# One layer: mLSTM and dilated attention, gated merge, feed-forward network

A Trainium2 kernel in Tile, and a series of changes to it. Each change is traced through the code, then its result is given.

The kernel normalises 1024 tokens, projects them with TensorE matmuls on operands split into a high and a low part, and runs an mLSTM and three groups of sliding-window attention with dilations. For each group, `attn_unit` stores queries and keys in DRAM sorted by token residue, and `attn_core` scores blocks in PSUM, adds a bias slice `bt` read from `R_d`, takes the exponential with the row maximum removed, and multiplies by the values. `attn_rows` and `attn_combine` turn the maxima `nm` and sums `ll` into weights per token, and `attn_sum` adds the three groups into `yb_d`, which `merge_b` projects. The gated merge, the output projection, the feed-forward part and the final norm follow. SBUF and PSUM tiles come from tagged slots, and the waits between engines follow from the reads and writes of each tile.

## The inputs

The reference program's inputs, by name, type and shape:

~~~text
x: float32 [1, 1024, 1024]
norm_mix_g: float32 [1, 1024]
w_in: float32 [1, 1024, 10760]
b_gate_if: float32 [1, 8]
conv_w: float32 [1, 4, 2048]
conv_b: float32 [1, 2048]
mlstm_norm_g: float32 [1, 1024]
w_proj_a: float32 [1, 1024, 1024]
w_proj_b: float32 [1, 512, 1024]
w_out: float32 [1, 1024, 1024]
norm_ffn_g: float32 [1, 1024]
w_gate: float32 [1, 1024, 2816]
w_up: float32 [1, 1024, 2816]
w_down: float32 [1, 2816, 1024]
rel_bias: float32 [32, 24]
norm_final_g: float32 [1024]
~~~

## The kernel

This version passes the check below. Parts that the changes do not touch are left out, as marked.

~~~python
import math
from contextlib import ExitStack
import numpy as np
import concourse.bass as bass
import concourse.tile as tile
from concourse import mybir
from concourse._compat import with_exitstack
F32 = mybir.dt.float32
F32R = mybir.dt.float32r
I32 = mybir.dt.int32
AF = mybir.ActivationFunctionType
ALU = mybir.AluOpType
AX = mybir.AxisListType
PSUM = bass.MemoryType.PSUM
DRAM = bass.MemoryType.DRAM
P = 128
S = 1024
D = 1024
NT = S // P
KD = D // P
D_FF = 2816
EPS = 1e-6
NEG = -1e30
C_QM, C_KM, C_VM, C_IF, C_O = 0, 1024, 2048, 3072, 3080
C_QA, C_KA, C_VA, C_GA, C_GB = 4104, 5640, 7176, 8712, 9736
NH = 4
DH = 256
DIL = (1, 4, 8)
def f(ap):
    return ap.bitcast(F32)
@with_exitstack
def layer_kernel(ctx, tc, x, norm_mix_g, w_in, b_gate_if, conv_w, conv_b, mlstm_norm_g,
                 w_proj_a, w_proj_b, w_out, norm_ffn_g, w_gate, w_up, w_down, rel_bias,
                 norm_final_g, cst, oh, out):
    nc = tc.nc
    ACT, DVE, POOL, PE, SP = nc.scalar, nc.vector, nc.gpsimd, nc.tensor, nc.sync
    cp = ctx.enter_context(tc.tile_pool(name="cp", bufs=1))
    sb = ctx.enter_context(tc.tile_pool(name="sb", bufs=1))
    ps = ctx.enter_context(tc.tile_pool(name="ps", bufs=1, space=PSUM))
    dr = ctx.enter_context(tc.tile_pool(name="dr", bufs=1, space=DRAM))
    SBT = dict(raw=2, whi=3, wlo=3, h=16, t=12, sm=2, u=4, e=2, c=6, s=3, pt=2, bias=1, num=1, st=2)
    PST = dict(mm=3, S=2, PT=2, PV=1)
    cnt = [0]
    def T(tag, shape, dt=F32):
        cnt[0] += 1
        return sb.tile(list(shape), dt, tag=tag, bufs=SBT[tag], name=f"{tag}{cnt[0]}")
    def PS(tag, shape=(P, 512)):
        cnt[0] += 1
        return ps.tile(list(shape), F32, tag=tag, bufs=PST[tag], name=f"p{tag}{cnt[0]}")
    def C(name, shape, dt=F32):
        return cp.tile(list(shape), dt, tag=name, name=name)
    def small(n):
        cnt[0] += 1
        return cp.tile([P, n], F32, tag="small", bufs=24, name=f"small{cnt[0]}")
    cs = C("cs", (P, 2, P))
    ident, dneg = cs[:, 0, :], cs[:, 1, :]
    ACT.dma_start(cs, cst[:, 0:2 * P].rearrange("p (a b) -> p a b", b=P))
    x_t = [T("t", (P, D)) for t in range(NT)]
    def load_x(t):
        SP.dma_start(x_t[t], x[t * P:(t + 1) * P, :])
# ... lines 61 to 73 left out
    load_x(1)
    def raw_piece(src, r0, nk, c0, ncol, tag="raw"):
        raw = T(tag, (P, nk, ncol))
        with tc.high_priority():
            SP.dma_start(raw, src[r0:r0 + nk * P, c0:c0 + ncol].rearrange("(k p) c -> p k c", p=P))
        return raw
    def split(dh, dl, src):
        with tc.high_priority():
            ACT.activation(dh, src, AF.Copy)
            POOL.tensor_tensor(dl, src, f(dh), op=ALU.subtract)
# ... lines 84 to 100 left out
    def inv_rms(dst, ssq, tag):
        n = dst.shape[-1]
        v, t1 = small(n), small(n)
        ACT.activation(t1, ssq, AF.Sqrt, bias=eps_c, scale=1.0 / D)
        DVE.tensor_scalar(v, ssq, 1.0 / D, EPS, op0=ALU.mult, op1=ALU.add)
        DVE.reciprocal(dst, t1)
        DVE.tensor_tensor(t1, dst, dst, op=ALU.mult)
        DVE.scalar_tensor_tensor(t1, t1, -0.5, v, op0=ALU.mult, op1=ALU.mult)
        DVE.scalar_tensor_tensor(dst, t1, 1.5, dst, op0=ALU.add, op1=ALU.mult)
    def sum_sq(ssq, xt):
        ACT.activation(T("sm", (P, D)), xt, AF.Square, accum_out=ssq)
# ... lines 112 to 134 left out
    x_t = None
    def w_tiles(src, r0, K, c0):
        res = [(T("whi", (P, K, P), F32R), T("wlo", (P, K, P), F32R)) for _ in range(2)]
        for p in range(0, K, 4):
            raw = raw_piece(src, r0 + p * P, 4, c0, 256)
            for m in range(2):
                split(res[m][0][:, p:p + 4, :], res[m][1][:, p:p + 4, :], raw[:, :, m * P:(m + 1) * P])
        return res
    def gemm_w(src, r0, K, c0, mov, evac):
        wt = w_tiles(src, r0, K, c0)
        for m, n in ((m, n) for m in range(2) for n in range(2)):
            wh, wl = wt[m]
            p = PS("mm")
            sl = slice(n * 512, (n + 1) * 512)
            for k in range(K):
                mh, ml = mov[k]
                PE.matmul(p, wh[:, k, :], mh[:, sl], start=(k == 0), stop=False)
                PE.matmul(p, wh[:, k, :], ml[:, sl], start=False, stop=False)
                PE.matmul(p, wl[:, k, :], mh[:, sl], start=False, stop=(k == K - 1))
            evac(m, n, p)
    def gemm_h(src, r0, c0, ncol, K, stat, evac, raws=None, ts=range(NT), tags=(("whi", "wlo"),) * 2, quick=False):
        pieces = []
        for kp in range(0, K, 4):
# ... lines 158 to 176 left out
        def __init__(self, lo_eng):
            self.lo_eng, self.t = lo_eng, {}
        def alloc(self, tag, *names):
            for nme in names:
                for k2 in range(2):
                    self.t[nme, k2] = (T(tag, (P, 2, 512), F32R), T(tag, (P, 2, 512), F32R))
        def put(self, name, k, src):
            hi, lo = (t_[:, k % 2, :] for t_ in self.t[name, k // 2])
            ACT.activation(hi, src, AF.Copy)
            self.lo_eng(name).tensor_tensor(lo, src, f(hi), op=ALU.subtract)
        def get(self, name):
            return [tuple(t_[:, k % 2, :] for t_ in self.t[name, k // 2]) for k in range(4)]
    PRODS = (("P1", "A11", "B11"), ("P7", "S3", "T3"), ("P6", "S2", "T2"), ("P5", "S1", "T1"),
             ("P2", "A12", "B21"), ("P4", "A22", "T4"), ("P3", "S4", "B22"))
    def w7(src, c0, done):
        r0, r1 = raw_piece(src, 0, 4, c0, 256), raw_piece(src, 4 * P, 4, c0, 256)
        a11, a21, a12, a22 = r0[:, :, :P], r0[:, :, P:], r1[:, :, :P], r1[:, :, P:]
# ... lines 194 to 201 left out
    def w_forms(full, names):
        ops = {}
        for i in range(0, len(names), 2):
            two = names[i:i + 2]
            wh, wl = (T(tg, (P, len(two), 4, P), F32R) for tg in ("whi", "wlo"))
            for j, nme in enumerate(two):
                split(wh[:, j], wl[:, j], full[nme])
                ops[nme] = (wh[:, j], wl[:, j])
        return ops
    def run_s(ops, name, B, bank, start):
        fa, fb = next(pr[1:] for pr in PRODS if pr[0] == name)
        wh, wl = ops[fa]
        for k in range(4):
            bh, bl = B[fb][k]
            PE.matmul(bank, wh[:, k, :], bh, start=start and k == 0, stop=False, skip_group_check=True)
            PE.matmul(bank, wh[:, k, :], bl, start=False, stop=False, skip_group_check=True)
            PE.matmul(bank, wl[:, k, :], bh, start=False, stop=k == 3, skip_group_check=True)
    def gemm_s_front(src, c0, B, evac, utag):
        raw = T("raw", (P, KD, P))
        SP.dma_start(raw, src[:, c0:c0 + P].rearrange("(k p) c -> p k c", p=P))
        ops = w_forms(dict(A11=raw[:, 0:4, :], A12=raw[:, 4:8, :]), ["A11", "A12"])
        ba, u1 = PS("mm"), T(utag, (P, 512))
        run_s(ops, "P1", B, ba, True)
        ACT.activation(u1, ba, AF.Copy)
        run_s(ops, "P2", B, ba, False)
        evac(0, 0, ba, None)
        return u1
    def gemm_s(src, c0, B, evac, bk=("mm",) * 4, u1=None):
        front = u1 is not None
        ops = w7(src, c0, ("A11", "A12") if front else ())
        ba, bc, u2, u3 = PS(bk[0]), PS(bk[1]), T("u", (P, 512)), T("u", (P, 512))
        if not front:
            run_s(ops, "P1", B, ba, True)
            u1 = T("u", (P, 512))
            with tc.high_priority():
                ACT.activation(u1, ba, AF.Copy)
        run_s(ops, "P7", B, bc, True)
        run_s(ops, "P6", B, ba, front)
        with tc.high_priority():
            if front:
                DVE.tensor_tensor(u2, u1, ba, op=ALU.add)
            else:
                ACT.activation(u2, ba, AF.Copy)
            DVE.tensor_tensor(u3, u2, bc, op=ALU.add)
        bd = PS(bk[2])
        run_s(ops, "P5", B, bd, True)
        evac(1, 1, bd, u3)
        if not front:
            bx = PS(bk[3])
            run_s(ops, "P2", B, bx, True)
            evac(0, 0, bx, u1)
        run_s(ops, "P4", B, bc, False)
        evac(1, 0, bc, u2)
        run_s(ops, "P3", B, bd, False)
        evac(0, 1, bd, u2)
    def natural(t):
        return slice(t * P, (t + 1) * P)
    RC = P // 8 + 7
    R_d = dr.tile([3, 8, RC, 384], F32, name="R_d", tag="R_d")
    def bias_rows():
        rb = C("rb", (33, 24))
        DVE.memset(rb, 1.0)
        SP.dma_start(rb[0:32, :], rel_bias)
        for g in range(3):
            oh_s = T("s", (33, 384))
            SP.dma_start(oh_s, oh[:, g * 384:(g + 1) * 384])
            pr = PS("PV")
            PE.matmul(pr[:8, :384], rb[:, g * 8:(g + 1) * 8], oh_s, start=True, stop=True)
            rs_ = T("s", (8, 384))
            ACT.activation(rs_, pr[:8, :384], AF.Copy)
            SP.dma_start(R_d[g], rs_[:, None, :].to_broadcast([8, RC, 384]))
    def perm_views(g, ap_nat, n):
        d = DIL[g]
        return ap_nat if d == 1 else ap_nat.rearrange("p (n r) -> p r n", r=d)
    def perm_dst(g, tile_, n):
        d = DIL[g]
        if d == 1:
            return tile_[:, n * 512:(n + 1) * 512]
        w = 512 // d
        return tile_.rearrange("p (r n) -> p r n", r=d)[:, :, n * w:(n + 1) * w]
    def nat_view(g, tile_, half):
        d = DIL[g]
        if d == 1:
            return tile_[:, half * 512:(half + 1) * 512]
        return tile_.rearrange("p (n r) -> p r n", r=d)[:, half * d // 2:(half + 1) * d // 2, :]
    def perm_cols(g, ap512):
        d = DIL[g]
        return ap512 if d == 1 else ap512.rearrange("p (r n) -> p r n", r=d // 2)
    def key_tokens(g):
        d = DIL[g]
        if d == 1:
            return natural
        per = S // d // P
        def tok(t):
            r, nb = divmod(t, per)
            return slice(r + d * nb * P, r + d * nb * P + d * (P - 1) + 1, d)
        return tok
    def key_blocks(g, qt):
        if g == 0:
            return [qt - 1, qt] if qt else [qt]
        if g == 1:
            return [qt - 1, qt] if qt % 2 else [qt]
        return [qt]
    nums_d = [[dr.tile([P, S], F32, name=f"num_d{g}{i}", tag=f"num_d{g}{i}") for i in range(4)] for g in range(3)]
    ml_d = dr.tile([2, 3, 8, S], F32, name="ml_d", tag="ml_d")
    c_d = dr.tile([3, 8, S], F32, name="c_d", tag="c_d")
    def h_stat(toks):
        return lambda k, t: (hT[k][0][:, toks(t)], hT[k][1][:, toks(t)])
    va_d = {(Pi, g): dr.tile([S, 256], F32, name=f"va_d{Pi}{g}", tag=f"va_d{Pi}{g}") for Pi in range(2) for g in range(3)}
    vm_d = [dr.tile([P, NT, DH], F32, name=f"vm_d{h}", tag=f"vm_d{h}") for h in range(NH)]
    ifp, bif = C("ifp", (P, NT, 8)), C("bif", (P, 8))
    def mlstm_v(h):
        vd = vm_d[h]
        nco = 264 if h == NH - 1 else 256
        st = [None]
        def ev_v(t, p):
            if t % 2 == 0:
                st[0] = T("u", (P, 2, DH))
            DVE.tensor_copy(st[0][:, t % 2, :], p[:, 0:DH])
            if h == NH - 1:
                DVE.tensor_tensor(ifp[:, t, :], p[:, DH:DH + 8], bif, op=ALU.add)
            if t % 2:
                SP.dma_start(vd[:, t - 1:t + 1, :], st[0])
        gemm_h(w_in, 0, C_VM + h * DH, nco, KD, h_stat(natural), ev_v, raw0 if h == NH - 1 else None,
               tags=(("whi", "wlo"), ("whi", "wlo") if h == NH - 1 else ("num", "sm")))
    def w7v(src, c0):
        def pieces(r0, cc, tag):
            if tag == "raw":
                raw = raw_piece(src, r0, 4, cc, 256)
                return [raw[:, 0:2, :], raw[:, 2:4, :]]
            return [raw_piece(src, r0 + 2 * P * i, 2, cc, 256, tag) for i in range(2)]
# ... lines 333 to 336 left out
        def form(src_):
            wh, wl = T("whi", (P, 4, 256), F32R), T("wlo", (P, 4, 256), F32R)
            for i in range(2):
                split(wh[:, 2 * i:2 * i + 2, :], wl[:, 2 * i:2 * i + 2, :], src_[i])
            return wh, wl
# ... lines 342 to 352 left out
    def gemm_sv(ops, stat, evac):
        prods = dict((n_, (a_, b_)) for n_, a_, b_ in PRODS)
        def banks(tag):
            return [PS(tg, (P, 2, 256)) for tg in ("mm", tag)]
        def run(name, bk, start):
            wh, wl = ops[prods[name][0]]
            for j in range(4):
                o = bk[j // 2][:, j % 2, :]
                for k in range(4):
                    sh, sl = stat(prods[name][1], k, j)
                    PE.matmul(o, sh, wh[:, k, :], start=start and j % 2 == 0 and k == 0, stop=False, skip_group_check=True)
                    PE.matmul(o, sh, wl[:, k, :], start=False, stop=False, skip_group_check=True)
                    PE.matmul(o, sl, wh[:, k, :], start=False, stop=k == 3, skip_group_check=True)
        def us():
            return [T(tg, (P, 2, 256)) for tg in ("s", "pt")]
# ... lines 368 to 380 left out
        bd = banks("PT")
        run("P5", bd, True)
        for i in range(2):
            evac(1, 1, i, bd[i], u3[i])
        bx = banks("PT")
        run("P2", bx, True)
        for i in range(2):
            evac(0, 0, i, bx[i], u1[i])
# ... lines 389 to 394 left out
    def v_stat(name, k, j):
        return tuple(t_[:, j * P:(j + 1) * P] for t_ in Bq[name][k])
    def attn_v(g):
        def ev(m, n, jp, p, add):
            t_ = T("u", (P, 2, 256))
            DVE.tensor_tensor(t_, p, add, op=ALU.add)
            r0 = (4 * n + 2 * jp) * P
            SP.dma_start(va_d[m, g][r0:r0 + 2 * P, :].rearrange("(j p) c -> p j c", p=P), t_)
        gemm_sv(w7v(w_in, C_VA + g * 512), v_stat, ev)
    def mlstm_v2(h):
        def ev(m, n, jp, p, add):
            t_ = T("u", (P, 2, DH))
            DVE.tensor_tensor(t_, p, add, op=ALU.add)
            SP.dma_start(vm_d[h + m][:, 4 * n + 2 * jp:4 * n + 2 * jp + 2, :], t_)
        gemm_sv(w7v(w_in, C_VM + h * DH), v_stat, ev)
    def attn_unit(c0, g, name):
        qd = dr.tile([2, P, S], F32, name=name, tag=name)
        def ev(m, n, p, add):
            t_ = T("e", (P, 512))
            d = DIL[g]
            with tc.high_priority():
                if d == 1:
                    DVE.tensor_tensor(t_, p, add, op=ALU.add)
                    SP.dma_start(qd[m, :, n * 512:(n + 1) * 512], t_)
                else:
                    tv = t_.rearrange("p (r n) -> p r n", r=d)
                    DVE.tensor_tensor(tv, perm_views(g, p, n), perm_views(g, add, n), op=ALU.add)
                    SP.dma_start(perm_dst(g, qd[m], n), tv)
        gemm_s(w_in, c0, Bq, ev)
        return qd
    def mlstm_unit(c0, name):
        qd = dr.tile([2, P, S], F32, name=name, tag=name)
        def ev(m, n, p, add):
            t_ = T("e", (P, 512))
            with tc.high_priority():
                DVE.tensor_tensor(t_, p, add, op=ALU.add)
                SP.dma_start(qd[m, :, n * 512:(n + 1) * 512], t_)
        gemm_s(w_in, c0, Bq, ev)
        return qd
    def attn_core(Pi, g, hp, qd, kd, nm, ll):
        h0 = 4 * Pi + 2 * hp
        bt = T("bias", (P, 2, 256))
        for a in range(2):
            SP.dma_start(bt[:, a, :], bass.AP(tensor=R_d.tensor, offset=R_d.offset + (g * 8 + h0 + a) * RC * 384 + 127,
                                              ap=[[384 - 8, P // 8], [384 - 1, 8], [1, 256]]))
        nq = 4 if g == 2 else 2
        pv = None
        num = T("num", (P, S))
        for q0 in range(0, NT, nq):
            if q0 % 4 == 0:
                kt0 = key_blocks(g, q0)[0]
                nk = q0 + 4 - kt0
                qT, kT, vt = T("c", (P, 512)), T("c", (P, nk * P)), T("c", (P, nk, P))
                SP.dma_start(qT, qd[hp, :, q0 * P:q0 * P + 512])
                SP.dma_start(kT, kd[hp, :, kt0 * P:(kt0 + nk) * P])
                d, vd = DIL[g], va_d[Pi, g][:, hp * P:(hp + 1) * P]
                if g == 0:
                    SP.dma_start(vt, vd[kt0 * P:(kt0 + nk) * P, :].rearrange("(b p) c -> p b c", p=P))
                elif g == 1:
                    for r in range(2):
                        SP.dma_start(vt[:, 2 * r:2 * r + 2, :], vd.rearrange("(b p d) c -> d p b c", d=d, p=P)[kt0 // 2 + r])
                else:
                    SP.dma_start(vt, vd.rearrange("(p d) c -> p d c", d=d)[:, kt0:kt0 + nk, :])
            blocks = [[(qt, b) for b in key_blocks(g, qt)] for qt in range(q0, q0 + nq)]
            width = sum(len(b) for b in blocks) * P
            sps = [PS("S") for _ in range(2)]
            o = 0
            for bl in blocks:
                qt, b0 = bl[0]
                w = len(bl) * P
                for a in range(2):
                    PE.matmul(sps[a][:, o:o + w], qT[a * 64:(a + 1) * 64, qt % 4 * P:(qt % 4 + 1) * P],
                              kT[a * 64:(a + 1) * 64, (b0 - kt0) * P:(b0 - kt0) * P + w], start=True, stop=True)
                o += w
            if q0 % 4 == 0:
                pv = PS("PV")
            pTs = []
            for a in range(2):
                c = h0 + a
                sp = sps[a]
                s = T("s", (P, 512))
                lens = [len(b) for b in blocks]
                if len(set(lens)) == 1:
                    w = lens[0] * P
                    sv = s[:, :width].rearrange("p (q w) -> p q w", w=w)
                    DVE.scalar_tensor_tensor(sv, sp[:, :width].rearrange("p (q w) -> p q w", w=w), 0.125,
                                             bt[:, a, None, 256 - w:].to_broadcast([P, nq, w]), op0=ALU.mult, op1=ALU.add)
                    DVE.tensor_reduce(nm[:, q0:q0 + nq, c:c + 1], sv, axis=AX.X, op=ALU.max, negate=True)
                else:
                    o = 0
                    for bl in blocks:
                        w = len(bl) * P
                        DVE.scalar_tensor_tensor(s[:, o:o + w], sp[:, o:o + w], 0.125, bt[:, a, 256 - w:], op0=ALU.mult, op1=ALU.add)
                        DVE.tensor_reduce(nm[:, bl[0][0], c:c + 1], s[:, o:o + w], axis=AX.X, op=ALU.max, negate=True)
                        o += w
                o = 0
                for bl in blocks:
                    qt, w = bl[0][0], len(bl) * P
                    ACT.activation(s[:, o:o + w], s[:, o:o + w], AF.Exp, bias=nm[:, qt, c:c + 1],
                                   accum_out=ll[:, qt, c:c + 1])
                    o += w
                tp = PS("PT")
                for i in range(width // P):
                    PE.transpose(tp[:, i * P:(i + 1) * P], s[:, i * P:(i + 1) * P], ident)
                pT = T("pt", (P, 512))
                DVE.tensor_copy(pT[:, :width], tp[:, :width])
                pTs.append(pT)
            i = 0
            for bl in blocks:
                o = (bl[0][0] % 4) * P
                for j, (qt, b) in enumerate(bl):
                    for a in range(2):
                        PE.matmul(pv[a * 64:(a + 1) * 64, o:o + P], vt[:, b - kt0, a * 64:(a + 1) * 64],
                                  pTs[a][:, i * P:(i + 1) * P], start=(j == 0), stop=(j == len(bl) - 1))
                    i += 1
            if (q0 + nq) % 4 == 0:
                half = (q0 + nq) // 4 - 1
                DVE.tensor_copy(nat_view(g, num, half), perm_cols(g, pv))
        SP.dma_start(nums_d[g][2 * Pi + hp], num)
    def attn_rows(g, nm, ll):
        d = DIL[g]
        w = 512 // d
        for i, src in enumerate((nm, ll)):
            rows = [T("s", (8, 512)) for _ in range(2)]
            for half in range(2):
                pr = PS("S")
                for j in range(4):
                    PE.transpose(pr[:8, j * P:(j + 1) * P], src[:, half * 4 + j, :], ident)
                if d == 1:
                    DVE.tensor_copy(rows[half], pr[:8, :])
                else:
                    pv_ = pr.rearrange("p (r n) -> p r n", r=d // 2)
                    for n in range(2):
                        dv = rows[n].rearrange("p (n r) -> p r n", r=d)
                        DVE.tensor_copy(dv[:, half * d // 2:(half + 1) * d // 2, :], pv_[:8, :, n * w:(n + 1) * w])
            for n in range(2):
                SP.dma_start(ml_d[i, g, :, n * 512:(n + 1) * 512], rows[n])
    def attn_combine():
        R1, R2 = C("cmb0", (P, 3, 64)), C("cmb1", (P, 3, 64))
        mn, den = T("pt", (P, 64)), T("pt", (P, 64))
        for i, R in enumerate((R1, R2)):
            SP.dma_start(R, bass.AP(tensor=ml_d.tensor, offset=ml_d.offset + i * 24 * S, ap=[[64, P], [8 * S, 3], [1, 64]]))
        DVE.tensor_tensor(mn, R1[:, 0, :], R1[:, 1, :], op=ALU.min)
        DVE.tensor_tensor(mn, mn, R1[:, 2, :], op=ALU.min)
        DVE.tensor_tensor(R1, mn[:, None, :].to_broadcast([P, 3, 64]), R1, op=ALU.subtract)
        ACT.activation(R1, R1, AF.Exp)
        DVE.tensor_tensor(R2, R1, R2, op=ALU.mult)
        DVE.tensor_tensor(den, R2[:, 0, :], R2[:, 1, :], op=ALU.add)
        DVE.tensor_tensor(den, den, R2[:, 2, :], op=ALU.add)
        DVE.reciprocal(den, den)
        DVE.tensor_tensor(R1, R1, den[:, None, :].to_broadcast([P, 3, 64]), op=ALU.mult)
        SP.dma_start(bass.AP(tensor=c_d.tensor, offset=c_d.offset, ap=[[64, P], [8 * S, 3], [1, 64]]), R1)
    yb_d = [dr.tile([P, S], F32, name=f"yb_d{i}", tag=f"yb_d{i}") for i in range(4)]
    def attn_sum(i):
        for n in range(2):
            sl = slice(n * 512, (n + 1) * 512)
            acc = None
            for g in range(3):
                cb, nu = T("c", (P, 512)), T("c", (P, 512))
                base = c_d[g, 2 * i]
                for a in range(2):
                    SP.dma_start(cb[a * 64:(a + 1) * 64, :],
                                 bass.AP(tensor=base.tensor, offset=base.offset + a * S + n * 512, ap=[[0, 64], [1, 512]]))
                SP.dma_start(nu, nums_d[g][i][:, sl])
                DVE.tensor_tensor(nu, cb, nu, op=ALU.mult)
                if g:
                    DVE.tensor_tensor(acc, acc, nu, op=ALU.add)
                else:
                    acc = nu
            SP.dma_start(yb_d[i][:, sl], acc)
    gt_d = dr.tile([24, P, S], F32, name="gt_d", tag="gt_d")
    G_A, G_B, G_O = 0, 8, 16
    gate_units = [(G_B + 2 * u, C_GB + u * 256) for u in range(4)] + [(G_O + 2 * u, C_O + u * 256) for u in range(4)] + \
        [(G_A + 2 * u, C_GA + u * 256) for u in range(4)]
    def gate_evac(i0):
        def ev(m, n, p, add):
            t_ = T("e", (P, 512))
            with tc.high_priority():
                DVE.tensor_tensor(t_, p, add, op=ALU.add)
                ACT.activation(t_, t_, AF.Tanh, scale=0.5)
                SP.dma_start(gt_d[i0 + m, :, n * 512:(n + 1) * 512], t_)
        return ev
    def load_gate(tag, i, n):
        t_ = T(tag, (P, 512))
        SP.dma_start(t_, gt_d[i, :, n * 512:(n + 1) * 512])
        return t_
    pm_ = param_cols("pm_", [(8, mlstm_norm_g.rearrange("(k p) -> k p", p=P)),
                             (8, norm_ffn_g.rearrange("(k p) -> k p", p=P)),
                             (16, conv_b.rearrange("(k p) -> k p", p=P)),
                             (64, conv_w.rearrange("j (k p) -> (j k) p", p=P))])
    g_ml, g_ffn, cb_ = C("g_ml", (P, KD)), pm_[:, 8:16], pm_[:, 16:32]
    DVE.tensor_scalar(g_ml, pm_[:, 0:8], 0.5, None, op0=ALU.mult)
    cw = pm_[:, 32:96].rearrange("p (j k) -> p k j", j=4)
    SP.dma_start(bif, bass.AP(tensor=b_gate_if.tensor, offset=b_gate_if.offset, ap=[[0, P], [1, 8]]))
    nm_d = dr.tile([NH, S], F32, name="nm_d", tag="nm_d")
    gates = {}
    def mlstm_gates():
        n = NT * NH
        ig, fg = ifp[:, :, 0:4], ifp[:, :, 4:8]
        def G(name):
            return C("g_" + name, (P, NT, NH))
        ezwq = T("s", (P, 4, NT, NH))
        e, z, w, q = (ezwq[:, i] for i in range(4))
        DVE.scalar_tensor_tensor(e, fg, -1.0, fg, op0=ALU.mult, op1=ALU.max)
        ACT.activation(e, e, AF.Exp, scale=-1.0)
        DVE.tensor_scalar(z, e, 2.0, None, op0=ALU.add)
        DVE.reciprocal(z, z)
        DVE.tensor_tensor(z, z, e, op=ALU.mult)
        DVE.tensor_tensor(w, z, z, op=ALU.mult)
        DVE.tensor_scalar(q, w, 1.0 / 19, None, op0=ALU.mult)
        for j in range(17, 1, -2):
            DVE.scalar_tensor_tensor(q, q, 1.0 / j, w, op0=ALU.add, op1=ALU.mult)
        DVE.scalar_tensor_tensor(q, q, 1.0, z, op0=ALU.add, op1=ALU.mult)
        DVE.tensor_scalar(q, q, -2.0, None, op0=ALU.mult)
        lf = G("lf")
        DVE.scalar_tensor_tensor(lf, fg, 0.0, q, op0=ALU.min, op1=ALU.add)
# ... lines 611 to 660 left out
    ya_d = [dr.tile([P, S], F32, name=f"ya_d{k}", tag=f"ya_d{k}") for k in range(KD)]
    def conv_silu(qd, base, a):
        xr, y = T("c", (P, 2, 259)), T("c", (P, 2, 256))
        rd = qd.rearrange("m p s -> p m s")
# ... lines 665 to 678 left out
    def mlstm_core(h, qd, kd):
        em, c0, c1, wi, wk, dec = (gates[n_] for n_ in ("em", "c", "c1", "wi", "wk", "dec"))
        st8 = None
        for hf in range(2):
# ... lines 683 to 688 left out
            for aa in range(2):
# ... lines 690 to 695 left out
                def nbc(i):
                    return nb[:, (i % 4) * P:(i % 4 + 1) * P]
# ... lines 698 to 717 left out
                E = T("pt", (P, 384))
# ... lines 719 to 763 left out
            for e in range(2):
                kt = 2 * h + e
                tp = PS("PT")
                for c in range(4):
                    PE.transpose(tp[:, c * P:(c + 1) * P], numS[:, c, e * P:(e + 1) * P], ident)
                t_ = load_gate("s", G_O + kt, hf)
                DVE.scalar_tensor_tensor(t_, t_, 1.0, tp, op0=ALU.add, op1=ALU.mult)
                ACT.activation(t_, t_, AF.Copy, scale=g_ml[:, kt:kt + 1])
                SP.dma_start(ya_d[kt][:, hf * 512:(hf + 1) * 512], t_)
    mlstm_v(3)
# ... lines 774 to 777 left out
    for k in range(4):
        fq = {}
        for name, kk, n, tg in (("11", k, 0, "pt"), ("12", k, 1, "pt"), ("22", 4 + k, 1, "s"), ("21", 4 + k, 0, "e")):
            fq[name] = T(tg, (P, 512))
            hi, lo = (h_[:, n * 512:(n + 1) * 512] for h_ in hT[kk])
            (DVE if name == "11" else POOL).tensor_tensor(fq[name], f(hi), f(lo), op=ALU.add)
        t1, tx = T("c", (P, 512)), T("st", (P, 512))
        t1s.append(t1)
        DVE.tensor_tensor(t1, fq["12"], fq["11"], op=ALU.subtract)
        DVE.tensor_tensor(tx, fq["22"], fq["12"], op=ALU.subtract)
# ... lines 788 to 790 left out
        DVE.tensor_tensor(fq["21"], fq["21"], fq["22"], op=ALU.subtract)
        q4.put("T4", k, fq["21"])
    Bq = {n_: q4.get(n_) for n_ in ("T2", "T3", "T4")}
    for name, k0, n in (("B11", 0, 0), ("T1", 0, 1), ("B21", 4, 0), ("B22", 4, 1)):
        Bq[name] = [tuple(h_[:, n * 512:(n + 1) * 512] for h_ in hT[k0 + k]) for k in range(4)]
    for k in range(4):
        hi, lo = Bq["T1"][k]
        ACT.activation(hi, t1s[k], AF.Copy)
        DVE.tensor_tensor(lo, t1s[k], f(hi), op=ALU.subtract)
    ORDER = "m0 a00 a01 r0 m1 a10 a11 r1 m2 a20 a21 r2 c m3 g0 s0 g1 s1 g2 s2 g3 s3 g8 g9 g10 g11".split()
    mlstm_gates()
    mlstm_v2(0)
    for g in range(3):
        attn_v(g)
    bias_rows()
    def gate_unit(i):
        i0, c0 = gate_units[i]
        gemm_s(w_in, c0, Bq, gate_evac(i0))
    nm, ll = ([C(f"{n_}{g}", (P, NT, 8)) for g in range(3)] for n_ in ("nm", "ll"))
    def attn_pair(g, Pi):
        qd = attn_unit(C_QA + g * 512 + Pi * 256, g, f"qa_d{g}{Pi}")
        kd = attn_unit(C_KA + g * 512 + Pi * 256, g, f"ka_d{g}{Pi}")
        for hp in range(2):
            attn_core(Pi, g, hp, qd, kd, nm[g], ll[g])
    def mlstm_head(h):
        qd = mlstm_unit(C_QM + h * DH, f"qm_d{h}")
        kd = mlstm_unit(C_KM + h * DH, f"km_d{h}")
        gate_unit(4 + h)
        mlstm_core(h, qd, kd)
    for step in ORDER:
        if step[0] == "a":
            attn_pair(int(step[1]), int(step[2]))
        elif step[0] == "r":
            attn_rows(int(step[1]), nm[int(step[1])], ll[int(step[1])])
        elif step[0] == "m":
            mlstm_head(int(step[1]))
        elif step[0] == "c":
            attn_combine()
        elif step[0] == "s":
            attn_sum(int(step[1]))
        else:
            gate_unit(int(step[1:]))
    mB_d = dr.tile([KD, P, S], F32, name="mB_d", tag="mB_d")
    def load_split(src, tag):
        res = [(T(tag, (P, S), F32R), T(tag, (P, S), F32R)) for _ in src]
        for s_, (hi, lo) in zip(src, res):
            for n in range(2):
                t_, sl = T("c", (P, 512)), slice(n * 512, (n + 1) * 512)
                SP.dma_start(t_, s_[:, sl])
                split(hi[:, sl], lo[:, sl], t_)
        return res
    def merge_b():
        ybs = load_split(yb_d, "t")
        qa = forms_a()
        for u in range(4):
            def ev_z(m, n, p):
                t_ = load_gate("s" if m == 0 else "pt", G_B + 2 * u + m, n)
                DVE.scalar_tensor_tensor(t_, t_, 1.0, p, op0=ALU.add, op1=ALU.mult)
                SP.dma_start(mB_d[2 * u + m, :, n * 512:(n + 1) * 512], t_)
            gemm_w(w_proj_b, 0, 4, u * 256, ybs, ev_z)
        return qa
    def merge_a(qa, late):
        late()
        Ba = {n_: qa.get(n_) for n_ in ("B11", "B21", "B22", "T1", "T2", "T3", "T4")}
        mg = [[None, None] for _ in range(KD)]
        def put(kt, n, t_):
            if n == 0 or kt < 6:
                pr = T("h" if n == 0 else "t" if kt < 4 else "sm", (P, 2, 512), F32R)
                hi, lo = pr[:, 0], pr[:, 1]
            else:
                hi, lo = T("c", (P, 512), F32R), T("c", (P, 512), F32R)
            mg[kt][n] = (hi, lo)
            ACT.activation(hi, t_, AF.Copy)
            (DVE if kt > 5 or n == 0 else POOL).tensor_tensor(lo, t_, f(hi), op=ALU.subtract)
        def fetch(n):
            for kt in range(6):
                t_ = T(("st", "bias", "st", "num")[kt % 4], (P, 512))
                SP.dma_start(t_, mg_d[kt, :, n * 512:(n + 1) * 512])
                put(kt, n, t_)
        for u in range(4):
            def ev(m, n, p, add):
                kt = 2 * u + m
                sl = slice(n * 512, (n + 1) * 512)
                if u == 3 and (m, n) == (1, 1):
                    wo.extend(raw_piece(w_out, kp * P, 4, 0, 256) for kp in (0, 4))
                tA, mB, xa = load_gate("pt", G_A + kt, n), T("e", (P, 512)), T("s", (P, 512))
                SP.dma_start(mB, mB_d[kt, :, sl])
                DVE.tensor_tensor(xa, p, add, op=ALU.add)
                DVE.scalar_tensor_tensor(tA, tA, 1.0, xa, op0=ALU.add, op1=ALU.mult)
                (DVE if u == 3 else POOL).tensor_tensor(tA, tA, mB, op=ALU.add)
                if u == 3:
                    put(kt, n, tA)
                    if (m, n) == (0, 0):
                        fetch(0)
                else:
                    SP.dma_start(mg_d[kt, :, sl], tA)
# ... lines 887 to 889 left out
    def forms_a():
        qa = Quads(lambda name: POOL if name in ("B11", "B21", "T3") else DVE)
        qa.alloc("h", "B11", "T3", "T2", "T1")
        qa.alloc("t", "B21")
        def load(tg, k, n):
            t_ = T(tg, (P, 512))
            SP.dma_start(t_, ya_d[k][:, n * 512:(n + 1) * 512])
            return t_
        for k in range(4):
            y11, y12, y22, y21 = load("c", k, 0), load("c", k, 1), load("c", 4 + k, 1), load("st", 4 + k, 0)
            qa.put("B11", k, y11)
            qa.put("B21", k, y21)
            t3 = T("c", (P, 512))
            DVE.tensor_tensor(t3, y22, y12, op=ALU.subtract)
            qa.put("T3", k, t3)
            DVE.tensor_tensor(y12, y12, y11, op=ALU.subtract)
            DVE.tensor_tensor(y22, y22, y12, op=ALU.subtract)
            qa.put("T2", k, y22)
            qa.put("T1", k, y12)
        def late():
            qa.alloc("t", "T4", "B22")
            t2 = qa.get("T2")
            for k in range(4):
                y21, y22, x2 = load("c", 4 + k, 0), load("c", 4 + k, 1), T("c", (P, 512))
                DVE.tensor_tensor(x2, f(t2[k][0]), f(t2[k][1]), op=ALU.add)
                DVE.tensor_tensor(y21, y21, x2, op=ALU.subtract)
                qa.put("T4", k, y21)
                qa.put("B22", k, y22)
        return qa, late
    mg_d = dr.tile([6, P, S], F32, name="mg_d", tag="mg_d")
    wo = []
    AB = ("mm", "mm", "S", "PT")
    qa, late = merge_b()
    mg = merge_a(qa, late)
    x1_d = dr.tile([S, D], F32, name="x1_d", tag="x1_d")
    act_d = dr.tile([512, S], F32, name="act_d", tag="act_d")
    f_d = [dr.tile([P, 512], F32, name=f"f_d{k}", tag=f"f_d{k}") for k in range(KD)]
# ... lines 927 to 932 left out
    def mg_stat(k, t):
        return tuple(t_[:, t % 4 * P:(t % 4 + 1) * P] for t_ in mg[k][t // 4])
    for half in range(2):
        ts = range(4 * half, 4 * half + 4)
        for u in range(4):
            def ev(t, p):
                sl = slice(u * 256, (u + 1) * 256)
                DVE.scalar_tensor_tensor(acc[t][:, sl], p, 0.5, acc[t][:, sl], op0=ALU.mult, op1=ALU.add)
# ... lines 941 to 985 left out
    NB = D_FF // 256
    NS = 9
    FORMS = ("B11", "T2", "B21", "T3", "T1", "T4", "B22")
    fm_d = [{nme: dr.tile([P, 512], F32, name=f"fm_d{b}{nme}", tag=f"fm_d{b}{nme}") for nme in FORMS} for b in range(NS)]
# ... lines 990 to 993 left out
        def ev_g(m, n, p, add):
            t_ = sil[m, n] = T("c", (P, 512))
            if add is not None:
                DVE.tensor_tensor(t_, p, add, op=ALU.add)
                p = t_
            ACT.activation(t_, p, AF.Silu)
# ... lines 1000 to 1026 left out
    X = [[T("c", (P, 2, 256)) for _ in range(2)] for _ in range(2)]
    BK, nf = 3, [-1]
    DTAG = dict(B11="t", T2="h", B21="t", T3="t", T1="h", T4="h", B22="h")
# ... lines 1030 to 1060 left out
            def form(src_):
                wh, wl = T("whi", (P, BK, 256), F32R), T("wlo", (P, BK, 256), F32R)
                for t_, ks in src_:
                    split(wh[:, ks, :], wl[:, ks, :], t_)
                return wh, wl
# ... lines 1066 to 1078 left out
            def banks():
                nb[0] += 1
                return [PS(tg, (P, 2, 256)) for tg in ("mm", ("S", "PT")[nb[0] % 2])]
            def run(nme, af, bk, start):
                wh, wl = ops[af]
                for j in range(4):
                    o = bk[j // 2][:, j % 2, :]
                    for k in range(BK):
                        sh, sl = (fo[nme][k][:, i, j * P:(j + 1) * P] for i in range(2))
                        PE.matmul(o, sh, wh[:, k, :], start=start and j % 2 == 0 and k == 0, stop=False, skip_group_check=True)
                        PE.matmul(o, sh, wl[:, k, :], start=False, stop=False, skip_group_check=True)
                        PE.matmul(o, sl, wh[:, k, :], start=False, stop=k == BK - 1, skip_group_check=True)
            def to_acc(m, n, bk):
                sl = slice(cg * 512 + m * 256, cg * 512 + (m + 1) * 256)
                for j in range(4):
                    a_ = acc[4 * n + j][:, sl]
                    DVE.tensor_tensor(a_, a_, bk[j // 2][:, j % 2, :], op=ALU.add)
            def to_x(bk, first=False):
                for i in range(2):
                    if first:
                        ACT.activation(X[cg][i], bk[i], AF.Copy)
                    else:
                        DVE.tensor_tensor(X[cg][i], X[cg][i], bk[i], op=ALU.add)
# ... lines 1102 to 1135 left out
    for k in range(K4):
        pair = T("t", (P, S), F32R), T("t", (P, S), F32R)
        for n in range(2):
# ... lines 1139 to 1142 left out
            split(pair[0][:, sl], pair[1][:, sl], ar)
        ac.append(pair)
    for t in range(NT):
        ssq, sd = small(2), small(1)
        for c in range(2):
            p = PS("mm")
            for k in range(K4):
                (ah, al), (wh, wl) = (t_[:, natural(t)] for t_ in ac[k]), wd[c][k]
                PE.matmul(p, ah, wh, start=(k == 0), stop=False)
                PE.matmul(p, ah, wl, start=False, stop=False)
                PE.matmul(p, al, wh, start=False, stop=(k == K4 - 1))
            sl = slice(c * 512, (c + 1) * 512)
            DVE.tensor_tensor(acc[t][:, sl], acc[t][:, sl], p, op=ALU.add)
            ACT.activation(T("s", (P, 512)), acc[t][:, sl], AF.Square, accum_out=ssq[:, c:c + 1])
        DVE.tensor_tensor(ssq[:, 0:1], ssq[:, 0:1], ssq[:, 1:2], op=ALU.add)
        inv_rms(sd, ssq[:, 0:1], f"o{t}")
        for c in range(2):
            sl = slice(c * 512, (c + 1) * 512)
            DVE.scalar_tensor_tensor(acc[t][:, sl], acc[t][:, sl], sd, gf[:, sl], op0=ALU.mult, op1=ALU.mult)
            (SP if c else ACT).dma_start(out[t * P:(t + 1) * P, sl], acc[t][:, sl])
_INS = ["x", "norm_mix_g", "w_in", "b_gate_if", "conv_w", "conv_b", "mlstm_norm_g", "w_proj_a",
        "w_proj_b", "w_out", "norm_ffn_g", "w_gate", "w_up", "w_down", "rel_bias", "norm_final_g"]
def _constants():
    idx = np.arange(P)
    ident = np.eye(P, dtype=np.float32)
    tri = (idx[:, None] <= idx[None, :]).astype(np.float32)
    dneg = np.where(idx[:, None] > idx[None, :], NEG, 0.0).astype(np.float32)
    ones = np.ones((P, P), np.float32)
    cst = np.concatenate([ident, dneg, tri, ones], axis=1)
    oh = np.zeros((33, 3, 384), np.float32)
    for g, dil in enumerate(DIL):
        for j in range(384):
            d = 255 - j
            if d < 0 or d > P or (g == 2 and d % 2):
                oh[32, g, j] = NEG
                continue
            n = d * dil
            b = n if n < 16 else min(31, 16 + int(np.float32(math.log(n / 16) / math.log(2048 / 16) * 16)))
            oh[b, g, j] = 1.0
    return cst, oh.reshape(33, 3 * 384)
def kernel(**inputs):
    import concourse.bacc as _bacc
    import concourse.tile as _tile
# ... lines 1186 to 1194 left out
    for name, a in arrays.items():
        args.append(nc.dram_tensor(name, a.shape, mybir.dt.from_np(a.dtype), kind="ExternalInput").ap())
    out = nc.dram_tensor("out", (1, S, D), F32, kind="ExternalOutput").ap()
    with _tile.TileContext(nc, schedule_with_timeline_sim=True) as tc:
        layer_kernel(tc, *args, out[0])
    r = _run(nc, [arrays], core_ids=[0])
    return r.results[0]["out"]
~~~

## The check

Each version is built for the chip and then run in the instruction-level simulator with its race detector on. The run must end, and the outputs must be finite and agree with the reference within bounds. A version can fail by a data race (a PSUM bank conflict among them), a semaphore race, a deadlock, NaN or inf, wrong values, a read of memory that it has not written, or a refusal by the build. The simulator fills memory that was never written with NaN and refuses most reads of bytes that still belong to an earlier tile. Tile gives a tile its slot at its first write; tiles of one tag take their slots in the order in which the code first writes them, while other ready work may be reordered; a deadlock over slots is found when the kernel is built.

## Change 1, to the kernel above

~~~diff
--- before.py
+++ after.py
@@ -25,7 +25,7 @@
 C_QA, C_KA, C_VA, C_GA, C_GB = 4104, 5640, 7176, 8712, 9736
 NH = 4
 DH = 256
-DIL = (1, 4, 8)
+DIL = (1, 4, 16)
 def f(ap):
     return ap.bitcast(F32)
 @with_exitstack
@@ -432,12 +432,14 @@
         gemm_s(w_in, c0, Bq, ev)
         return qd
     def attn_core(Pi, g, hp, qd, kd, nm, ll):
+        if g == 2:
+            return attn_core64(Pi, hp, qd, kd, nm, ll)
         h0 = 4 * Pi + 2 * hp
         bt = T("bias", (P, 2, 256))
         for a in range(2):
             SP.dma_start(bt[:, a, :], bass.AP(tensor=R_d.tensor, offset=R_d.offset + (g * 8 + h0 + a) * RC * 384 + 127,
                                               ap=[[384 - 8, P // 8], [384 - 1, 8], [1, 256]]))
-        nq = 4 if g == 2 else 2
+        nq = 2
         pv = None
         num = T("num", (P, S))
         for q0 in range(0, NT, nq):
@@ -450,11 +452,9 @@
                 d, vd = DIL[g], va_d[Pi, g][:, hp * P:(hp + 1) * P]
                 if g == 0:
                     SP.dma_start(vt, vd[kt0 * P:(kt0 + nk) * P, :].rearrange("(b p) c -> p b c", p=P))
-                elif g == 1:
+                else:
                     for r in range(2):
                         SP.dma_start(vt[:, 2 * r:2 * r + 2, :], vd.rearrange("(b p d) c -> d p b c", d=d, p=P)[kt0 // 2 + r])
-                else:
-                    SP.dma_start(vt, vd.rearrange("(p d) c -> p d c", d=d)[:, kt0:kt0 + nk, :])
             blocks = [[(qt, b) for b in key_blocks(g, qt)] for qt in range(q0, q0 + nq)]
             width = sum(len(b) for b in blocks) * P
             sps = [PS("S") for _ in range(2)]
@@ -510,6 +510,58 @@
             if (q0 + nq) % 4 == 0:
                 half = (q0 + nq) // 4 - 1
                 DVE.tensor_copy(nat_view(g, num, half), perm_cols(g, pv))
+        SP.dma_start(nums_d[g][2 * Pi + hp], num)
+    def attn_core64(Pi, hp, qd, kd, nm, ll):
+        g, h0 = 2, 4 * Pi + 2 * hp
+        d, vd = DIL[g], va_d[Pi, g][:, hp * P:(hp + 1) * P]
+        bt = T("bias", (P, 2, 256))
+        for a in range(2):
+            for e in range(2):
+                SP.dma_start(bt[e * 64:(e + 1) * 64, a, 0:64],
+                             bass.AP(tensor=R_d.tensor, offset=R_d.offset + (g * 8 + h0 + a) * RC * 384 + 255,
+                                     ap=[[384 - 8, 8], [384 - 1, 8], [1, 64]]))
+        num = T("num", (P, S))
+        for H in range(2):
+            qT, kT, vt = T("c", (P, 512)), T("c", (P, 512)), T("c", (P, 4, P))
+            for t_, src in ((qT, qd), (kT, kd)):
+                SP.dma_start(t_, src[hp, :, H * 512:(H + 1) * 512])
+            for u in range(2):
+                SP.dma_start(vt[u * 64:(u + 1) * 64], vd.rearrange("(n r) c -> n r c", r=d)[:, 8 * H + 4 * u:8 * H + 4 * u + 4, :])
+            sps = [PS("S") for _ in range(2)]
+            for q, u, e in ((q, u, e) for q in range(2) for u in range(2) for e in range(2)):
+                r = slice((4 * u + 2 * q + e) * 64, (4 * u + 2 * q + e + 1) * 64)
+                for a in range(2):
+                    PE.matmul(sps[a][e * 64:(e + 1) * 64, (2 * q + u) * 64:(2 * q + u + 1) * 64],
+                              qT[a * 64:(a + 1) * 64, r], kT[a * 64:(a + 1) * 64, r], start=True, stop=True)
+            pTs = []
+            for a in range(2):
+                c = h0 + a
+                s = T("s", (P, 512))
+                sv = s[:, :256].rearrange("p (b w) -> p b w", w=64)
+                DVE.scalar_tensor_tensor(sv, sps[a][:, :256].rearrange("p (b w) -> p b w", w=64), 0.125,
+                                         bt[:, a, None, 0:64].to_broadcast([P, 4, 64]), op0=ALU.mult, op1=ALU.add)
+                DVE.tensor_reduce(nm[:, 4 * H:4 * H + 4, c].rearrange("p (u q) -> p q u", u=2),
+                                  sv.rearrange("p (q u) w -> p q u w", q=2), axis=AX.X, op=ALU.max, negate=True)
+                for q in range(2):
+                    for u in range(2):
+                        t, o = 4 * H + 2 * u + q, (2 * q + u) * 64
+                        ACT.activation(s[:, o:o + 64], s[:, o:o + 64], AF.Exp, bias=nm[:, t, c:c + 1],
+                                       accum_out=ll[:, t, c:c + 1])
+                tp = PS("PT")
+                for q in range(2):
+                    PE.transpose(tp[:, q * P:(q + 1) * P], s[:, q * P:(q + 1) * P], ident)
+                pT = T("pt", (P, 512))
+                DVE.tensor_copy(pT[:, :256], tp[:, :256])
+                pTs.append(pT)
+            pv = [PS("PV"), PS("PT")]
+            for q, e, u in ((q, e, u) for q in range(2) for e in range(2) for u in range(2)):
+                r = 2 * q + e
+                for a in range(2):
+                    PE.matmul(pv[u][a * 64:(a + 1) * 64, r * 64:(r + 1) * 64], vt[u * 64:(u + 1) * 64, r, a * 64:(a + 1) * 64],
+                              pTs[a][u * 64:(u + 1) * 64, q * P + e * 64:q * P + (e + 1) * 64], start=True, stop=True)
+            nv = num.rearrange("p (n r) -> p r n", r=d)
+            for u in range(2):
+                DVE.tensor_copy(nv[:, 8 * H + 4 * u:8 * H + 4 * u + 4, :], pv[u][:, 0:256].rearrange("p (r n) -> p r n", r=4))
         SP.dma_start(nums_d[g][2 * Pi + hp], num)
     def attn_rows(g, nm, ll):
         d = DIL[g]
@@ -1173,7 +1225,7 @@
     for g, dil in enumerate(DIL):
         for j in range(384):
             d = 255 - j
-            if d < 0 or d > P or (g == 2 and d % 2):
+            if d < 0 or d > P:
                 oh[32, g, j] = NEG
                 continue
             n = d * dil
~~~

The change raises the third dilation in `DIL` from 8 to 16, drops the odd-distance mask from `oh`, and adds `attn_core64`, which handles that group in 64-token residue blocks. Two things are to be checked: whether the residue order in `nm` and `ll` written by `attn_core64` matches what `attn_rows` unpacks, and whether `bt` holds the bias for each query-key distance the reference allows.

In `attn_core64`, residue 8H + 4u + 2q + e is scored into partitions from 64e, column block 2q + u. Its maxima reach `nm[:, 4 * H:4 * H + 4, c]` through `"p (u q) -> p q u"`, and `ll` uses `t, o = 4 * H + 2 * u + q`. Tile t therefore holds residue 2t in its lower 64 partitions and 2t + 1 in its upper ones. `attn_rows`, with d = 16, transposes four tiles per half and views the 512 columns as 8 residues of 64, so column 128j + p belongs to residue 8·half + 2j + p // 64. The two orders agree. `vt` holds the values of residue 8H + 4u + 2q + e in partitions from 64u, block 2q + e, where the transpose puts that residue's keys, and `nv` scatters `pv[u]` to the same residues.

The `bt` read starts at column 255, and entry (p, c) is column 255 - p + c, where d = p - c and n = 16(p - c). Columns span 192 to 318 of 384 and rows end at 14 of 23. Negative d is `NEG`. The kernel above admits even d at stride 8, so its distances are 0, 16, up to 1008. Here p - c from 0 to 63 gives the same n, and `b` depends on n alone.

Verdict: it passes the check.

Result: the version passed the check.

## Change 2, on top of change 1

~~~diff
--- before.py
+++ after.py
@@ -1225,7 +1225,7 @@
     for g, dil in enumerate(DIL):
         for j in range(384):
             d = 255 - j
-            if d < 0 or d > P:
+            if d < 0 or d > P or (g == 2 and d % 2):
                 oh[32, g, j] = NEG
                 continue
             n = d * dil
~~~

The change adds a condition in `_constants` that sets odd `d` to `NEG` for the third group, while `DIL` stays at (1, 4, 16) and `attn_core64` is untouched. Two things are to be checked: whether the `oh` columns for group 2 admit every token distance that the reference attends to, and whether the `bt` slice read in `attn_core64` steps through `R_d` in the same distance unit.

`attn_core64` works on 64 positions of one residue modulo 16, so one position is 16 tokens. In the version it starts from, `oh` admits every d from 0 to 128 for group 2, and p - c reaches 63, which gives token distances 0, 16, 32, up to 1008. The kernel above admits the same set, as even steps of 8 tokens. With the new condition only even d remains, and under `DIL[2]` = 16 that means 0, 32, up to 992. The 32 distances 16, 48, up to 1008 become `NEG`.

The `bt` read starts at column 255, and its two row strides move back one column per query. Entry (p, c) is column 255 - p + c, where d = 255 - j = p - c. The slice thus steps in units of one position, 16 tokens, and does not skip the columns of odd d: every second key of each query receives -1e30.

After the maximum is removed, the `AF.Exp` line gives those keys weight zero. A query at p = 1 loses its only earlier key, and one at p = 63 loses 32 of 64. Both `ll` and the value sums of group 2 come out wrong.

Verdict: it gives wrong values.

Result: the version gave wrong values.

~~~text
output 0 (1, 1024, 1024): relative error 1.459e-01 (under 2e-2 is asked for); farthest at (0, 966, 395): -53.973899841308594 for -14.618249893188477
~~~

## Change 3, on top of change 1

~~~diff
--- before.py
+++ after.py
@@ -25,7 +25,8 @@
 C_QA, C_KA, C_VA, C_GA, C_GB = 4104, 5640, 7176, 8712, 9736
 NH = 4
 DH = 256
-DIL = (1, 4, 16)
+DIL = (1, 4, 8)
+DILS = (1, 4, 16)
 def f(ap):
     return ap.bitcast(F32)
 @with_exitstack
@@ -268,27 +269,28 @@
             pr = PS("PV")
             PE.matmul(pr[:8, :384], rb[:, g * 8:(g + 1) * 8], oh_s, start=True, stop=True)
             rs_ = T("s", (8, 384))
-            ACT.activation(rs_, pr[:8, :384], AF.Copy)
-            SP.dma_start(R_d[g], rs_[:, None, :].to_broadcast([8, RC, 384]))
+            w = 192 if g == 2 else 384
+            ACT.activation(rs_[:, :w], pr[:8, 1:384:2] if g == 2 else pr[:8, :384], AF.Copy)
+            SP.dma_start(R_d[g, :, :, :w], rs_[:, None, :w].to_broadcast([8, RC, w]))
     def perm_views(g, ap_nat, n):
-        d = DIL[g]
+        d = DILS[g]
         return ap_nat if d == 1 else ap_nat.rearrange("p (n r) -> p r n", r=d)
     def perm_dst(g, tile_, n):
-        d = DIL[g]
+        d = DILS[g]
         if d == 1:
             return tile_[:, n * 512:(n + 1) * 512]
         w = 512 // d
         return tile_.rearrange("p (r n) -> p r n", r=d)[:, :, n * w:(n + 1) * w]
     def nat_view(g, tile_, half):
-        d = DIL[g]
+        d = DILS[g]
         if d == 1:
             return tile_[:, half * 512:(half + 1) * 512]
         return tile_.rearrange("p (n r) -> p r n", r=d)[:, half * d // 2:(half + 1) * d // 2, :]
     def perm_cols(g, ap512):
-        d = DIL[g]
+        d = DILS[g]
         return ap512 if d == 1 else ap512.rearrange("p (r n) -> p r n", r=d // 2)
     def key_tokens(g):
-        d = DIL[g]
+        d = DILS[g]
         if d == 1:
             return natural
         per = S // d // P
@@ -411,7 +413,7 @@
         qd = dr.tile([2, P, S], F32, name=name, tag=name)
         def ev(m, n, p, add):
             t_ = T("e", (P, 512))
-            d = DIL[g]
+            d = DILS[g]
             with tc.high_priority():
                 if d == 1:
                     DVE.tensor_tensor(t_, p, add, op=ALU.add)
@@ -449,7 +451,7 @@
                 qT, kT, vt = T("c", (P, 512)), T("c", (P, nk * P)), T("c", (P, nk, P))
                 SP.dma_start(qT, qd[hp, :, q0 * P:q0 * P + 512])
                 SP.dma_start(kT, kd[hp, :, kt0 * P:(kt0 + nk) * P])
-                d, vd = DIL[g], va_d[Pi, g][:, hp * P:(hp + 1) * P]
+                d, vd = DILS[g], va_d[Pi, g][:, hp * P:(hp + 1) * P]
                 if g == 0:
                     SP.dma_start(vt, vd[kt0 * P:(kt0 + nk) * P, :].rearrange("(b p) c -> p b c", p=P))
                 else:
@@ -513,12 +515,12 @@
         SP.dma_start(nums_d[g][2 * Pi + hp], num)
     def attn_core64(Pi, hp, qd, kd, nm, ll):
         g, h0 = 2, 4 * Pi + 2 * hp
-        d, vd = DIL[g], va_d[Pi, g][:, hp * P:(hp + 1) * P]
+        d, vd = DILS[g], va_d[Pi, g][:, hp * P:(hp + 1) * P]
         bt = T("bias", (P, 2, 256))
         for a in range(2):
             for e in range(2):
                 SP.dma_start(bt[e * 64:(e + 1) * 64, a, 0:64],
-                             bass.AP(tensor=R_d.tensor, offset=R_d.offset + (g * 8 + h0 + a) * RC * 384 + 255,
+                             bass.AP(tensor=R_d.tensor, offset=R_d.offset + (g * 8 + h0 + a) * RC * 384 + 127,
                                      ap=[[384 - 8, 8], [384 - 1, 8], [1, 64]]))
         num = T("num", (P, S))
         for H in range(2):
@@ -564,7 +566,7 @@
                 DVE.tensor_copy(nv[:, 8 * H + 4 * u:8 * H + 4 * u + 4, :], pv[u][:, 0:256].rearrange("p (r n) -> p r n", r=4))
         SP.dma_start(nums_d[g][2 * Pi + hp], num)
     def attn_rows(g, nm, ll):
-        d = DIL[g]
+        d = DILS[g]
         w = 512 // d
         for i, src in enumerate((nm, ll)):
             rows = [T("s", (8, 512)) for _ in range(2)]
@@ -1225,7 +1227,7 @@
     for g, dil in enumerate(DIL):
         for j in range(384):
             d = 255 - j
-            if d < 0 or d > P:
+            if d < 0 or d > P or (g == 2 and d % 2):
                 oh[32, g, j] = NEG
                 continue
             n = d * dil
~~~

The change puts (1, 4, 8) back in `DIL` for building `oh`, adds `DILS` with 16 for the layouts, and stores every second bias column of group 2 in `R_d`. Two things are to be checked: whether offset 127 in `attn_core64` reads the right distance from written columns of `R_d`, and whether every layout user of group 2 takes its dilation from `DILS`.

For group 2, `pr[:8, 1:384:2]` copies columns j = 2k + 1 into 192 columns k. There d = 255 - j = 254 - 2k, always even, so the columns that the mask sets to `NEG` for odd d are never copied. With `DIL[2]` = 8 the bucket uses n = 8d = 16(127 - k). Offset 127 in `attn_core64` makes entry (p, c) column k = 127 - p + c, hence n = 16(p - c), the distance of two positions in one residue modulo 16. For c > p, d is negative and the entry is `NEG`; for p - c = 63, d = 126 stays within P. Columns span 64 to 190, below the 192 written, and rows end at 14 of 23, so the unwritten tail of `R_d[2]` is not read.

In the lines printed, the users of a dilation for layout are `perm_views`, `perm_dst`, `nat_view`, `perm_cols`, `key_tokens`, `attn_unit`, `attn_core`, `attn_core64` and `attn_rows`, and each now reads `DILS`. Storing, scoring, scattering and unpacking all use 16 residues of 64. Of the lines printed, only `_constants` still loops over `DIL`, where the stride of 8 belongs to the doubled d.

Verdict: it passes the check.

Result: the version passed the check.

## Change 4, on top of change 3

~~~diff
--- before.py
+++ after.py
@@ -269,20 +269,19 @@
             pr = PS("PV")
             PE.matmul(pr[:8, :384], rb[:, g * 8:(g + 1) * 8], oh_s, start=True, stop=True)
             rs_ = T("s", (8, 384))
-            w = 192 if g == 2 else 384
-            ACT.activation(rs_[:, :w], pr[:8, 1:384:2] if g == 2 else pr[:8, :384], AF.Copy)
-            SP.dma_start(R_d[g, :, :, :w], rs_[:, None, :w].to_broadcast([8, RC, w]))
+            ACT.activation(rs_, pr[:8, :384], AF.Copy)
+            SP.dma_start(R_d[g], rs_[:, None, :].to_broadcast([8, RC, 384]))
     def perm_views(g, ap_nat, n):
-        d = DILS[g]
+        d = DIL[g]
         return ap_nat if d == 1 else ap_nat.rearrange("p (n r) -> p r n", r=d)
     def perm_dst(g, tile_, n):
-        d = DILS[g]
+        d = DIL[g]
         if d == 1:
             return tile_[:, n * 512:(n + 1) * 512]
         w = 512 // d
         return tile_.rearrange("p (r n) -> p r n", r=d)[:, :, n * w:(n + 1) * w]
     def nat_view(g, tile_, half):
-        d = DILS[g]
+        d = DIL[g]
         if d == 1:
             return tile_[:, half * 512:(half + 1) * 512]
         return tile_.rearrange("p (n r) -> p r n", r=d)[:, half * d // 2:(half + 1) * d // 2, :]
@@ -599,23 +598,24 @@
         DVE.tensor_tensor(R1, R1, den[:, None, :].to_broadcast([P, 3, 64]), op=ALU.mult)
         SP.dma_start(bass.AP(tensor=c_d.tensor, offset=c_d.offset, ap=[[64, P], [8 * S, 3], [1, 64]]), R1)
     yb_d = [dr.tile([P, S], F32, name=f"yb_d{i}", tag=f"yb_d{i}") for i in range(4)]
-    def attn_sum(i):
-        for n in range(2):
-            sl = slice(n * 512, (n + 1) * 512)
-            acc = None
-            for g in range(3):
-                cb, nu = T("c", (P, 512)), T("c", (P, 512))
-                base = c_d[g, 2 * i]
-                for a in range(2):
-                    SP.dma_start(cb[a * 64:(a + 1) * 64, :],
-                                 bass.AP(tensor=base.tensor, offset=base.offset + a * S + n * 512, ap=[[0, 64], [1, 512]]))
-                SP.dma_start(nu, nums_d[g][i][:, sl])
-                DVE.tensor_tensor(nu, cb, nu, op=ALU.mult)
-                if g:
-                    DVE.tensor_tensor(acc, acc, nu, op=ALU.add)
-                else:
-                    acc = nu
-            SP.dma_start(yb_d[i][:, sl], acc)
+    def sum_load(i, n):
+        sl, tiles = slice(n * 512, (n + 1) * 512), []
+        for g in range(3):
+            cb, nu = T("c", (P, 512)), T("c", (P, 512))
+            base = c_d[g, 2 * i]
+            for a in range(2):
+                SP.dma_start(cb[a * 64:(a + 1) * 64, :],
+                             bass.AP(tensor=base.tensor, offset=base.offset + a * S + n * 512, ap=[[0, 64], [1, 512]]))
+            SP.dma_start(nu, nums_d[g][i][:, sl])
+            tiles.append((cb, nu))
+        return tiles
+    def sum_add(i, n, tiles):
+        acc = tiles[0][1]
+        for g, (cb, nu) in enumerate(tiles):
+            DVE.tensor_tensor(nu, cb, nu, op=ALU.mult)
+            if g:
+                DVE.tensor_tensor(acc, acc, nu, op=ALU.add)
+        SP.dma_start(yb_d[i][:, n * 512:(n + 1) * 512], acc)
     gt_d = dr.tile([24, P, S], F32, name="gt_d", tag="gt_d")
     G_A, G_B, G_O = 0, 8, 16
     gate_units = [(G_B + 2 * u, C_GB + u * 256) for u in range(4)] + [(G_O + 2 * u, C_O + u * 256) for u in range(4)] + \
@@ -624,9 +624,10 @@
         def ev(m, n, p, add):
             t_ = T("e", (P, 512))
             with tc.high_priority():
-                DVE.tensor_tensor(t_, p, add, op=ALU.add)
+                ins = DVE.tensor_tensor(t_, p, add, op=ALU.add)
                 ACT.activation(t_, t_, AF.Tanh, scale=0.5)
                 SP.dma_start(gt_d[i0 + m, :, n * 512:(n + 1) * 512], t_)
+            return ins
         return ev
     def load_gate(tag, i, n):
         t_ = T(tag, (P, 512))
@@ -851,15 +852,22 @@
         hi, lo = Bq["T1"][k]
         ACT.activation(hi, t1s[k], AF.Copy)
         DVE.tensor_tensor(lo, t1s[k], f(hi), op=ALU.subtract)
-    ORDER = "m0 a00 a01 r0 m1 a10 a11 r1 m2 a20 a21 r2 c m3 g0 s0 g1 s1 g2 s2 g3 s3 g8 g9 g10 g11".split()
+    ORDER = "m0 a00 a01 r0 m1 a10 a11 r1 m2 a20 a21 r2 c m3 g0 g1 g2 g3 g8 g9 g10 g11".split()
     mlstm_gates()
     mlstm_v2(0)
     for g in range(3):
         attn_v(g)
     bias_rows()
-    def gate_unit(i):
+    def gate_unit(i, part=None):
         i0, c0 = gate_units[i]
-        gemm_s(w_in, c0, Bq, gate_evac(i0))
+        base, tiles, calls = gate_evac(i0), part and sum_load(*part), [0]
+        def ev(m, n, p, add):
+            ins = base(m, n, p, add)
+            calls[0] += 1
+            if part and calls[0] == 2:
+                with tc.issue_after(getattr(ins, "ins", ins)):
+                    sum_add(*part, tiles)
+        gemm_s(w_in, c0, Bq, ev)
     nm, ll = ([C(f"{n_}{g}", (P, NT, 8)) for g in range(3)] for n_ in ("nm", "ll"))
     def attn_pair(g, Pi):
         qd = attn_unit(C_QA + g * 512 + Pi * 256, g, f"qa_d{g}{Pi}")
@@ -871,6 +879,7 @@
         kd = mlstm_unit(C_KM + h * DH, f"km_d{h}")
         gate_unit(4 + h)
         mlstm_core(h, qd, kd)
+    npart = 0
     for step in ORDER:
         if step[0] == "a":
             attn_pair(int(step[1]), int(step[2]))
@@ -880,10 +889,9 @@
             mlstm_head(int(step[1]))
         elif step[0] == "c":
             attn_combine()
-        elif step[0] == "s":
-            attn_sum(int(step[1]))
         else:
-            gate_unit(int(step[1:]))
+            gate_unit(int(step[1:]), divmod(npart, 2))
+            npart += 1
     mB_d = dr.tile([KD, P, S], F32, name="mB_d", tag="mB_d")
     def load_split(src, tag):
         res = [(T(tag, (P, S), F32R), T(tag, (P, S), F32R)) for _ in src]
@@ -897,8 +905,9 @@
         ybs = load_split(yb_d, "t")
         qa = forms_a()
         for u in range(4):
+            gts = {(m, n): load_gate("s" if m == 0 else "pt", G_B + 2 * u + m, n) for m in range(2) for n in range(2)}
             def ev_z(m, n, p):
-                t_ = load_gate("s" if m == 0 else "pt", G_B + 2 * u + m, n)
+                t_ = gts[m, n]
                 DVE.scalar_tensor_tensor(t_, t_, 1.0, p, op0=ALU.add, op1=ALU.mult)
                 SP.dma_start(mB_d[2 * u + m, :, n * 512:(n + 1) * 512], t_)
             gemm_w(w_proj_b, 0, 4, u * 256, ybs, ev_z)
~~~

The change stores full bias rows in `R_d`, returns `perm_views`, `perm_dst` and `nat_view` to `DIL`, and splits `attn_sum` into `sum_load` and `sum_add` inside `gate_unit`. Two things are to be checked: whether `tv` in `attn_unit` and the views from `perm_views` and `perm_dst` share one shape and token order, and whether offset 127 in `attn_core64` addresses the intended distances in `R_d`.

In `attn_unit`, d = `DILS[2]` = 16, so `tv` is [128, 16, 32], while `perm_views` and `perm_dst` take `DIL[2]` = 8 and give [128, 8, 64]. Each operand has its own access pattern, and all hold 512 elements per partition; the Trainium skill's page on DVE scalar operands and write accounting asks that the written count match. Paired in order, column block B = 2r + n of `qd` receives tokens 512n + 8i + r. `attn_core64` takes block B as residue B modulo 16, as `vt` does. Block 1 thus sets queries and keys 512, 520, up to 1016 against values 1, 17, up to 1009.

`R_d[2]` now holds all 384 columns, with d = 255 - j in steps of 8 tokens. Offset 127 puts entry (p, c) at column 127 - p + c, so d = 128 + p - c. For c < p, d exceeds P and the entry is `NEG`: every earlier key is masked. For c ≥ p with c - p even, d lies between 66 and 128 and is admitted, so later positions pass. This second fault enters the same `sv` line as the first and alone makes group 2 wrong.

Verdict: it gives wrong values.

Result: the version gave wrong values.

~~~text
output 0 (1, 1024, 1024): relative error 2.674e-01 (under 2e-2 is asked for); farthest at (0, 4, 911): -23.775367736816406 for 25.765636444091797
~~~
